# A change to a kernel

A Trainium2 kernel in raw Bass. Each change is traced through the code before it is run; then its result is given, and at the end why.

## The inputs

From the reference program:

~~~python
D_MODEL = 1024
BATCH = 1
SEQ = 512
DEPTH = 2
N_MIXERS = 2
EPS = 1e-6
SSM_EXPAND = 2
SSM_D_INNER = SSM_EXPAND * D_MODEL
SSM_HEAD_DIM = 64
SSM_HEADS = SSM_D_INNER // SSM_HEAD_DIM
SSM_GROUPS = 8
SSM_HEADS_PER_GROUP = SSM_HEADS // SSM_GROUPS
SSM_STATE = 128
SSM_CONV = 4
SSM_CHUNK = 128
SSM_BC_DIM = SSM_GROUPS * SSM_STATE
SSM_CONV_DIM = SSM_D_INNER + 2 * SSM_BC_DIM
SSM_IN_DIM = SSM_D_INNER + SSM_CONV_DIM + SSM_HEADS
ATT_HEAD_DIM = 64
ATT_Q_HEADS = D_MODEL // ATT_HEAD_DIM
ATT_KV_HEADS = 4
ATT_GQA = ATT_Q_HEADS // ATT_KV_HEADS
ATT_WIDTH = ATT_Q_HEADS * ATT_HEAD_DIM
ATT_KV_WIDTH = ATT_KV_HEADS * ATT_HEAD_DIM
ATT_IN_DIM = 2 * ATT_WIDTH + 2 * ATT_KV_WIDTH
WINDOW = 128
ATT_BLOCK = 128
ROPE_THETA = 500000.0
ROPE_DIM = ATT_HEAD_DIM // 4
N_SSM_LAYERS = (DEPTH + 1) // 2
N_ATT_LAYERS = DEPTH // 2
N_META = 16
BLOCK_Q = 128
ROPE_THETA_2 = 10000.0
RMS_EPS = 1e-6
DA_HEADS = 8
DA_HEAD_DIM = 64
DSA_HEADS = 16
DSA_HEAD_DIM = 64
IDX_HEADS = 8
def setup_inputs(seed=0):
    out = dict(first_inputs(seed))
    for name, value in second_inputs(seed + 1).items():
        if name != "x":
            out[name + "_2"] = value
    return out
def setup_inputs(seed=0):
    import zlib
    import numpy as np
    out = dict(_drawn_inputs(seed))
    spreads = {}
    factors = {'att_sinks': 5.256,
     'da_norm_2': 3.997,
     'da_lambda_q1_2': 8.0,
     'da_lambda_k1_2': 3.408,
     'da_lambda_q2_2': 2.951,
     'da_subln_2': 5.237,
     'dsa_norm_2': 6.074,
     'dsa_idx_k_norm_2': 8.0,
     'ffn_norm_2': 4.202,
     'ffn_conv_b_2': 4.296}
    for name, (base, spread) in spreads.items():
        noise = np.random.default_rng([zlib.crc32(name.encode()), seed]).standard_normal(out[name].shape)
        drawn = base * np.exp(spread * noise) if base else spread * noise
        out[name] = __import__('jax').numpy.asarray(drawn.astype(out[name].dtype))
    for name, factor in factors.items():
        out[name] = (out[name] * factor).astype(out[name].dtype)
    return out
~~~

## The kernel

This version passes the check below. Parts that the changes do not touch are left out, as marked.

~~~python
import concourse.bass as bass
from concourse import mybir
from contextlib import ExitStack
import numpy as np
F32 = mybir.dt.float32
F32R = mybir.dt.float32r
BF16 = mybir.dt.bfloat16
I32 = mybir.dt.int32
ACT = mybir.ActivationFunctionType
ALU = mybir.AluOpType
AX = mybir.AxisListType
P = 128
DM = 1024
KT = DM // P
SEQ = 512
# ... lines 16 to 21 left out
GROUPS = 8
CHUNKS = SEQ // P
SSM_HEADS = 32
RPG = SSM_HEADS // GROUPS
# ... lines 26 to 30 left out
TILES = [(a, min(P, T2 - a)) for a in range(0, T2, P)]
LAMBDA_INIT = 0.2
V_PRE, V_POST, V_GATE, V_CB = 0, 16, 32, 48
V_DA, V_DSA, V_FFN, V_FIN, V_SUB, V_IDX = 80, 88, 96, 112, 120, 121
V_CW = P
# ... lines 36 to 52 left out
    before = np.where(np.arange(P)[None] > np.arange(P)[:, None], 0, NEG).astype(np.float32)
# ... lines 54 to 60 left out
def wait(eng, sem, value):
    if not isinstance(value, int) or value > 0:
        eng.wait_ge(sem, value)
class Steps:
    def __init__(self, sem):
        self.sem, self.per, self.base, self.k = sem, 0, 0, 0
    def begin(self, i):
        self.base, self.k = i * self.per, 0
    def mark(self, ins):
        ins.then_inc(self.sem, 1)
        self.k += 1
    def settle(self, eng):
        eng.wait_ge(self.sem, self.base + self.k)
    def end(self):
        self.per = self.per or self.k
        assert self.per == self.k
class Stream:
    def __init__(self, iterations, units, kt, source, dmas=1):
        self.iterations, self.units, self.kt, self.source, self.dmas = iterations, units, kt, source, dmas
        self.depth = 3 if units % 3 == 0 else 2
        self.slots, self.pre = [2 * d * kt * P for d in range(self.depth)], 0
        assert iterations == 1 or units % self.depth == 0
    def after(self, i, u, d):
        u += d
        if u >= self.units:
            i, u = i + 1, u - self.units
        return None if isinstance(i, int) and i >= self.iterations else (i, u)
class Core:
    def __init__(self, nc, a, out, ctx):
        self.nc, self.a, self.out, self.ctx = nc, a, out, ctx
        sb = self.sb
# ... lines 92 to 96 left out
        self.wide, self.wide_parts = self.two_names("wide", [P, FT, T2])
# ... lines 98 to 112 left out
        self.dexp = sb("dexp", [P, 16])
        self.nsink = sb("nsink", [P, 16])
        self.wdt = sb("wdt", [P, KT, SSM_HEADS])
        self.ps = ctx.enter_context(nc.psum_tensor("ps", [P, 8, 512], F32))
# ... lines 117 to 123 left out
        self.acc, self.sq, self.rstd = sb("norm_acc", [P, T2]), sb("norm_sq", [P, T2]), sb("norm_rstd", [P, T2])
        names = ("high", "low", "squared", "accumulated", "summed", "rstd_steps", "post_steps", "normalised")
        self.nsem = {x: self.sem("norm_" + x) for x in names}
        self.ncount = {x: 0 for x in names}
# ... lines 128 to 131 left out
    def sb(self, name, shape, dt=F32, ctx=None):
        return (ctx or self.ctx).enter_context(self.nc.sbuf_tensor(name, shape, dt))
    def sem(self, name):
        return self.ctx.enter_context(self.nc.semaphore(name))
    def col(self, c):
        return self.vec[:, c:c + 1] if isinstance(c, int) else self.vec[:, bass.ds(c, 1)]
# ... lines 138 to 142 left out
    def load(self, sp, st, i, u, refill=False):
# ... lines 144 to 150 left out
        st.base = list(self.loads)
        st.first = self.split
# ... lines 153 to 166 left out
    def high(self, act, st, at):
        if at is None:
            return
        i, u = at
        act.wait_ge(self.loaded[u], st.base[u] + 16 * st.dmas * (i + 1))
        self.nc.scalar.activation(self.part(st, u, 0), self.slot(u, st.kt), ACT.Copy).then_inc(self.w_high, 1)
# ... lines 173 to 178 left out
    def low_on_vector(self, dve, st, at):
        if at is None:
            return
        i, u = at
        dve.wait_ge(self.w_high, st.first + st.units * i + u + 1)
        self.nc.vector.tensor_tensor(self.part(st, u, 1), self.slot(u, st.kt), self.part(st, u, 0).bitcast(F32), ALU.subtract).then_inc(self.w_low, 1)
# ... lines 185 to 193 left out
    def product(self, st, u, out, x, start=True, stop=True, before=None, tiles=None):
# ... lines 195 to 207 left out
        self.k, self.kt, self.x, self.high, self.low = k, kt, x, high, low
# ... lines 209 to 213 left out
        k.nc.scalar.activation(self.high(f), self.x(f), ACT.Copy).then_inc(k.nsem["high"], 1)
    def dve(self, dve, f):
        k = self.k
        dve.wait_ge(k.nsem["high"], self.base["high"] + f + 1)
# ... lines 218 to 228 left out
def setup(k, first, tables):
    nc, a, ps = k.nc, k.a, k.ps
    with ExitStack() as ctx:
        def sb(n, s, d=F32):
            return k.sb(n, s, d, ctx)
# ... lines 234 to 268 left out
        with nc.Block() as block:
            @block.sync
            def _(sp):
                sp.dma_start(k.cst[:, 0:P], const[:, 0:P]).then_inc(s_ident, 16)
                for j, c in enumerate((0, DM // 2)):
                    sp.dma_start(xin[:, :, c:c + DM // 2], a["x"][0, :, c:c + DM // 2].rearrange("(t p) d -> p t d", p=P)).then_inc(s_x[j], 16)
                sp.dma_start(meta[:], a["meta_tokens_2"]).then_inc(s_x[1], 16)
                for dst, src in rows:
                    sp.dma_start(dst, src).then_inc(s_row, 16)
                sp.dma_start(k.cst[:, P:], const[:, P:]).then_inc(s_cst, 16)
                for u in range(first.units):
                    k.load(sp, first, 0, u)
            @block.gpsimd
            def _(pool):
                pool.dma_start(k.wdt[:], cols(a["ssm_w_in"][0], 0, KT, 6144, SSM_HEADS)).then_inc(s_small, 16)
                for dst, src in small:
                    pool.dma_start(dst, src).then_inc(s_small, 16)
                pool.dma_start(tables.posi, a["positions"].to_broadcast([P, SEQ])).then_inc(s_small, 16)
                pool.wait_ge(s_small, 16 * (2 + len(small)))
                pool.wait_ge(s_cst, 16)
            @block.tensor
            def _(pe):
# ... lines 291 to 306 left out
            def _(act):
                for f in range(KT):
                    act.wait_ge(s_xfree, f + 1)
                    act.wait_ge(ns["accumulated"], f + 1)
                    nc.scalar.activation(k.sq[:, 0:SEQ], k.res[:, f, META:T2], ACT.Square).then_inc(ns["squared"], 1)
            @block.vector
            def _(dve):
                steps = Steps(k.sem("setup_steps"))
                def do(ins):
                    steps.mark(ins)
                    steps.settle(dve)
# ... lines 318 to 326 left out
                        nc.vector.tensor_tensor(k.acc[:, 0:SEQ], k.acc[:, 0:SEQ], k.sq[:, 0:SEQ], ALU.add).then_inc(ns["accumulated"], 1)
# ... lines 328 to 357 left out
        def do(ins):
            steps.mark(ins)
            steps.settle(dve)
# ... lines 361 to 386 left out
class Norm:
# ... lines 388 to 400 left out
    def sum_over_partitions(self, T, bank, x, first=True, last=True):
# ... lines 402 to 424 left out
        nc.scalar.activation(self.view(k.sq, T), total, ACT.Ln, scale=1.0 / (self.kt * P), bias=k.eps[:]).then_inc(n["rstd_steps"], 1)
# ... lines 426 to 442 left out
    def high(self, act):
        if self.spread:
            for f in range(self.kt):
                act.wait_ge(self.k.nsem["normalised"], self.base["normalised"] + f + 1)
                self.spread.act(act, f)
    def dve(self, dve):
        nc, k, n, at = self.k.nc, self.k, self.k.nsem, self.base
        dve.wait_ge(n["rstd_steps"], at["rstd_steps"] + 2)
        if self.post:
            y, gain, res, tmp, _ = self.post
            for f in range(self.kt):
                if f >= 2:
                    dve.wait_ge(n["post_steps"], at["post_steps"] + 2 * f - 2)
                nc.vector.scalar_tensor_tensor(tmp[:, f % 2, :], y(f), k.col(gain + f), k.rstd[:, 0:SEQ], ALU.mult, ALU.mult).then_inc(n["post_steps"], 1)
                dve.wait_ge(n["post_steps"], at["post_steps"] + 2 * f + 1)
                nc.vector.tensor_tensor(res(f), res(f), tmp[:, f % 2, :], ALU.add).then_inc(n["post_steps"], 1)
            dve.wait_ge(n["rstd_steps"], at["rstd_steps"] + 4)
# ... lines 460 to 466 left out
class StepSizes:
# ... lines 468 to 498 left out
    def act_split(self, act):
        act.wait_ge(self.k.tables_loaded, 16 * 10)
        self.k.nc.scalar.activation(self.w_hi[:], self.k.wdt[:], ACT.Copy).then_inc(self.s_split, 1)
    def act_rows(self, act):
        act.wait_ge(self.s_pe, 1)
        self.k.nc.scalar.activation(self.rows[:], self.k.ps[0:SSM_HEADS, 2, :], ACT.Copy).then_inc(self.s_rows, 1)
    def act_prefix_rows(self, act):
        act.wait_ge(self.s_pe, 3)
        self.k.nc.scalar.activation(self.rows[:], self.k.ps[0:SSM_HEADS, 2, :], ACT.Copy).then_inc(self.s_rows, 1)
    def act_softplus(self, act):
        nc = self.k.nc
        act.wait_ge(self.steps.sem, 3)
        nc.scalar.activation(self.e[:], self.e[:], ACT.Exp, scale=-1.0).then_inc(self.s_act, 1)
        act.wait_ge(self.steps.sem, 4)
        nc.scalar.activation(self.big[:], self.u[:], ACT.Ln).then_inc(self.s_act, 1)
    def act_decays(self, act):
        nc, dts = self.k.nc, self.dts
        act.wait_ge(self.steps.sem, 15)
        nc.scalar.activation(dts[:, 3, :, :], self.e[:], ACT.Exp).then_inc(self.s_act, 1)
        nc.scalar.activation(dts[:, 4, :, :], self.k.ps[:, 4, 0:self.n].rearrange("p (c h) -> p c h", c=CHUNKS), ACT.Exp).then_inc(self.s_act, 1)
    def dve_split(self, dve):
        dve.wait_ge(self.s_split, 1)
        self.k.nc.vector.tensor_tensor(self.w_lo[:], self.k.wdt[:], self.w_hi[:].bitcast(F32), ALU.subtract).then_inc(self.s_split, 1)
    def dve(self, dve, st):
        k, n, dts, steps = self.k, self.n, self.dts, self.steps
        raw, e, u, r, big = self.raw, self.e, self.u, self.r, self.big
        def do(ins):
            steps.mark(ins)
            steps.settle(dve)
# ... lines 528 to 544 left out
        do(v.scalar_tensor_tensor(dts[:, 2, :, :], raw[:], 0.0, r[:], ALU.max, ALU.add))
        do(v.tensor_copy(u[:], dts[:, 2, :, :]))
        do(v.tensor_tensor(dts[:, 0, :, :], u[:], head(3), ALU.mult))
        k.low_on_vector(dve, st, (0, 4))
        dve.wait_ge(self.s_pe, 3)
        pre, tot = (k.ps[:, b, 0:n].rearrange("p (c h) -> p c h", c=CHUNKS) for b in (3, 4))
        do(v.tensor_copy(dts[:, 1, :, :], pre))
        do(v.tensor_tensor(e[:], tot, dts[:, 1, :, :], ALU.subtract))
        dve.wait_ge(self.s_act, 4)
def ssm(k, st, nxt, pre, tables):
    nc, ps = k.nc, k.ps
    v = nc.vector
    with ExitStack() as ctx:
        def sb(n, s, d=F32):
            return k.sb("ssm_" + n, s, d, ctx)
        u, cw, cv, zs = k.wide[:, 16:20, 0:3 + SEQ], sb("conv", [P, 4, SEQ]), sb("xbc", [P, 4, SEQ]), k.wide[:, 20:22, 0:SEQ]
        gs = sb("group", [P, 5 * CHUNKS, RPG])
        xt, xd, bt = sb("xdt", [P, 2 * P]), sb("xend", [P, 2 * P]), sb("btok", [P, P])
        cbm, seg, mm = sb("cb", [P, P]), sb("seg", [P, RPG, P]), sb("m", [P, RPG, P])
        ebc, cs = sb("ebc", [P, RPG, P]), sb("cs", [P, RPG, P])
# ... lines 565 to 578 stand in the diff
        k.ncount["squared"] += 2 * GROUPS
# ... lines 580 to 585 stand in the diff
                def prefix(s, c, refill=True):
                    if refill:
                        sp.wait_ge(sem["seg"], 4 * s + c - 3)
                        sp.sem_inc(k.granted, 1)
                        if c:
                            sp.wait_ge(sem["ebc"], 3 * s + c - 3)
                            sp.sem_inc(k.granted, 1)
                    src = scratch[bass.ds(RPG * s, RPG), c * P:(c + 1) * P].unsqueeze(0).to_broadcast([P, RPG, P])
                    sp.dma_start(bc[:, c], src).then_inc(s_bc[c], 16)
                def refills(i, s, again=True):
                    for u in range(st.units):
# ... lines 597 to 603 left out
                with sp.Fori(2, GROUPS) as i:
                    refills(i, i - 1)
                for c in range(CHUNKS):
                    prefix(GROUPS - 1, c)
                sp.wait_ge(k.w_low, st.first + st.units * st.iterations)
                for u in range(nxt.units):
                    k.load(sp, nxt, 0, u)
            @block.tensor
            def _(pe):
                def piece(i, p):
                    k.split_ready(pe, st, i, p)
                    wait(pe, sem["lin_free"], 6 * i + p - 1)
                    first = isinstance(i, int) and i == p == 0
                    k.product(st, p, ps[:, p % 2, :], k.hx(0, SEQ), before=(lambda f: pre.ready(pe, f)) if first else None).then_inc(sem["lin_done"], 1)
# ... lines 618 to 625 stand in the diff
                        m = nc.tensor.transpose(TR[:, q * P:(q + 1) * P], cv[:, q, t], k.ident)
                    m.then_inc(sem["tr"], 1)
                    wait(pe, sem["cbm"], n)
                    nc.tensor.matmul(CB[:, 0:P], cv[:, 2, t], cv[:, 3, t], start=True, stop=True).then_inc(sem["cb"], 1)
                def out(s, c):
                    n = 4 * s + c
                    wait(pe, sem["m"], n + 1)
                    if c == 0:
                        wait(pe, sem["gate"], 2 * s)
                    else:
                        wait(pe, sem["state"], 3 * s + c)
                        wait(pe, sem["cs"], 3 * s + c)
                    for r in range(RPG):
                        o = Y[r // 2][64 * (r % 2):64 * (r % 2) + 64, c * P:(c + 1) * P]
                        m = nc.tensor.matmul(o, xt[:, 64 * r:64 * r + 64], mm[:, r, :], start=True, stop=c == 0)
                        if c:
                            m = nc.tensor.matmul(o, hs[:, 64 * r:64 * r + 64], cs[:, r, :], start=False, stop=True)
                    if c < CHUNKS - 1:
                        wait(pe, sem["bt"], n + 1)
                        wait(pe, sem["xd"], n + 1)
                        m = nc.tensor.matmul(S[:, 0:2 * P], bt[:], xd[:], start=True, stop=True)
                    m.then_inc(sem["y"], 1)
                def step(i, lin=True, scan=True):
                    for p in range(6):
                        if lin:
                            piece(i, p)
                        if not scan and p == 0:
                            dt.pe_raw(pe)
                        if not scan and p == 1:
                            dt.pe_tokens(pe)
                        if not scan and p == 2:
                            dt.pe_sums(pe)
                        if scan:
                            if 1 <= p <= 4:
                                out(i - 1, p - 1)
                            if p <= 3:
                                prep(i - 1, p)
                pre.pe(pe)
                step(0, scan=False)
                step(1)
                with pe.Fori(2, GROUPS) as i:
                    step(i)
# ... lines 668 to 746 stand in the diff
            @block.vector
            def _(dve):
                def do(ins):
# ... lines 750 to 769 stand in the diff
                    wait(dve, sem["y"], n)
                    x4 = xt[:].rearrange("p (r d) -> p r d", r=RPG)
                    v.tensor_tensor(x4, TR[:, 0:2 * P].rearrange("p (r d) -> p r d", r=RPG),
# ... lines 773 to 847 stand in the diff
        k.ncount["normalised"] -= KT
        self.k, self.gain, self.st, self.last, self.waiting = k, gain, st, last, waiting
        self.s_free, self.freed, self.low_on_vector = s_free, freed, low_on_vector
        self.spread = Spread(k, KT, None, lambda f: k.h_parts[:, f, :], lambda f: k.h_parts[:, KT + f, :])
    def high(self, act, f):
        k = self.k
        k.nc.scalar.activation(self.spread.high(f), k.res[:, f, :], ACT.Copy, scale=k.col(self.gain + f)).then_inc(k.nsem["high"], 1)
    def low(self, dve, f):
        k, s = self.k, self.spread
        dve.wait_ge(k.nsem["high"], s.base["high"] + f + 1)
        k.nc.vector.scalar_tensor_tensor(s.low(f), k.res[:, f, :], k.col(self.gain + f), s.high(f).bitcast(F32),
                                         ALU.mult, ALU.subtract).then_inc(k.nsem["low"], 1)
    def square(self, act, f):
        k = self.k
        k.nc.scalar.activation(k.sq[:], k.res[:, f, :], ACT.Square).then_inc(k.nsem["squared"], 1)
    def add(self, dve, f):
        k, n, at = self.k, self.k.nsem, self.norm.base
        dve.wait_ge(n["squared"], at["squared"] - KT + f + 1)
        k.nc.vector.tensor_tensor(k.acc[:], k.acc[:], k.sq[:], ALU.add).then_inc(n["accumulated"], 1)
        dve.wait_ge(n["accumulated"], at["accumulated"] - KT + f + 1)
    def act(self, act):
        k, st = self.k, self.st
# ... lines 870 to 877 left out
        k, st = self.k, self.st
# ... lines 879 to 883 left out
    def rstd_ready(self, dve):
        dve.wait_ge(self.k.nsem["rstd_steps"], self.norm.base["rstd_steps"] + 2)
# ... lines 886 to 888 left out
def project(k, name, st, nxt, ksplit, x, parts, T, store, stored, pre=None, given=None, gain=None, low_on_vector=True):
    nc, ps = k.nc, k.ps
    hs = halves(T)
# ... lines 892 to 899 left out
    b_sq, b_acc = k.ncount["squared"], k.ncount["accumulated"]
    k.ncount["squared"] += tiles * st.iterations
    k.ncount["accumulated"] += 1 + tiles * st.iterations
# ... lines 903 to 907 left out
    after = None if gain is None else Deferred(k, gain, nxt, s_free, per * st.iterations + b_done, lambda dve: take(dve, st.iterations - 1, tiles - 1),
                                               nxt.pre, low_on_vector)
    with nc.Block() as block:
        @block.sync
        def _(sp):
            k.stream(sp, st, nxt)
        @block.tensor
        def _(pe):
# ... lines 916 to 937 left out
        def _(act):
            def step(i):
                for u in range(st.units):
                    tile, part = divmod(u, ksplit)
                    end = i == st.iterations - 1 and tile == tiles - 1 if after else False
                    if part == ksplit - 1:
                        if end:
                            return
                        act.wait_ge(s_free, per * i + b_done + (tile + 1) * len(hs))
# ... lines 947 to 957 left out
                            nc.scalar.activation(k.sq[:, 0:T], stored(tiles * i + tile), ACT.Square).then_inc(n["squared"], 1)
# ... lines 959 to 977 left out
        def _(dve):
# ... lines 979 to 990 left out
            def step(i):
                for t in range(tiles):
                    end = i == st.iterations - 1 and t == tiles - 1 if after else False
# ... lines 994 to 1009 left out
                    dve.wait_ge(n["squared"], tiles * i + b_sq + t + 1)
                    nc.vector.tensor_tensor(k.acc[:, 0:T], k.acc[:, 0:T], k.sq[:, 0:T], ALU.add).then_inc(n["accumulated"], 1)
                    dve.wait_ge(n["accumulated"], tiles * i + b_acc + t + 2)
# ... lines 1013 to 1020 left out
def swa(k, st, nxt, pre):
    nc, ps = k.nc, k.ps
    v = nc.vector
    with ExitStack() as ctx:
        def sb(n, s, d=F32):
            return k.sb("swa_" + n, s, d, ctx)
        raw, rop = sb("raw", [P, 3, SEQ]), sb("roped", [P, 3, SEQ])
        vT, vt, gate = sb("vT", [P, SEQ]), sb("v", [P, 4, 64]), k.wide[:, 8:16, 0:SEQ]
# ... lines 1029 to 1032 left out
        sem = {x: k.sem("swa_" + x) for x in (
            "lin_done", "lin_free", "rot", "rope", "vtr", "v", "s", "nm", "exp", "es", "pn", "t", "pt", "pv", "out")}
        steps = Steps(k.sem("swa_steps"))
        S = ps[:, 2:4, :].rearrange("p b (x j) -> p (b x) j", x=2)
# ... lines 1037 to 1041 left out
        with nc.Block() as block:
            @block.sync
            def _(sp):
                k.stream(sp, st, nxt)
            @block.tensor
            def _(pe):
                def piece(i, q):
                    k.split_ready(pe, st, i, q)
                    wait(pe, sem["lin_free"], 6 * i + q - 1)
                    first = isinstance(i, int) and i == q == 0
                    k.product(st, q, ps[:, q % 2, :], k.hx(0, SEQ), before=(lambda f: pre.ready(pe, f)) if first else None).then_inc(sem["lin_done"], 1)
                def rot(s, q):
                    pe.wait_ge(sem["lin_free"], 6 * s + order[q] + 1)
# ... lines 1055 to 1060 left out
                    pe.wait_ge(sem["lin_free"], 6 * s + 2)
# ... lines 1062 to 1125 left out
            def _(act):
                def evict(i, q):
                    act.wait_ge(sem["lin_done"], 6 * i + q + 1)
# ... lines 1129 to 1132 left out
                        nc.scalar.activation(raw[:, order.index(q), :], src, ACT.Copy).then_inc(sem["lin_free"], 1)
                    elif q == 1:
                        wait(act, sem["vtr"], i)
                        nc.scalar.activation(vT[:], src, ACT.Copy).then_inc(sem["lin_free"], 1)
                    else:
                        nc.scalar.activation(gate[:, bass.ds(2 * i + q - 4, 1), :].rearrange("p a t -> p (a t)"), src, ACT.Silu).then_inc(sem["lin_free"], 1)
# ... lines 1139 to 1156 left out
                def step(i, lin=True, att=True):
                    s = i - 1
                    for q in range(6):
                        if att:
                            if q == 2:
                                vtok(s)
                                exps(s, 0)
                            if q >= 3:
                                store_pt(s, q - 3)
                                exps(s, q - 2)
                        if lin:
                            evict(i, q)
                    if att:
                        store_pt(s, 3)
# ... lines 1171 to 1179 left out
            def _(dve):
                def do(ins):
                    steps.mark(ins)
                    steps.settle(dve)
# ... lines 1184 to 1188 left out
                        dve.wait_ge(sem["lin_free"], 6 * s + order[q] + 1)
# ... lines 1190 to 1211 left out
                    dve.wait_ge(sem["lin_free"], 6 * s + 6)
# ... lines 1213 to 1223 left out
def pairs(k, name, st, nxt, diff, pre=None, mb=None, vall=None, head=None):
    sync_first, pool_first, pe_first, act_first, dve_first = head or (lambda engine: None,) * 5
    nc, ps = k.nc, k.ps
# ... lines 1227 to 1236 left out
    with ExitStack() as ctx:
        def sb(n, s, d=F32):
            return k.sb(f"{name}_{n}", s, d, ctx)
# ... lines 1240 to 1249 left out
        sem = {x: k.sem(f"{name}_{x}") for x in (
            "lin_done", "lin_free", "cos", "rot", "rope", "v", "s", "nm", "exp", "pn", "t", "pt", "pv", "o") + (
            ("vtr", "osq", "oss", "rstd", "out", "turn") if diff else ())}
        steps = Steps(k.sem(name + "_steps"))
        S = ps[:, 2:6, :].rearrange("p (c x) j -> p c (x j)", c=2)
# ... lines 1255 to 1258 left out
        with nc.Block() as block:
            @block.sync
            def _(sp):
                sync_first(sp)
                k.stream(sp, st, nxt)
            @block.gpsimd
            def _(pool):
                pool_first(pool)
                if not diff:
                    k.low_all(pool, st)
            @block.tensor
            def _(pe):
# ... lines 1271 to 1275 left out
                        wait(pe, sem["lin_free"], NP * i + q - 1)
# ... lines 1277 to 1279 left out
                        m.then_inc(sem["lin_done"], 1)
                def rot(s, q):
                    if q == 0:
                        pe.wait_ge(sem["lin_free"], NP * s + NP)
# ... lines 1284 to 1316 left out
                def trans(s, n):
                    _, nq = TILES[n]
# ... lines 1319 to 1334 left out
                def pv(s, n):
                    _, nq = TILES[n]
# ... lines 1337 to 1348 left out
                def squares(s):
                    pe.wait_ge(sem["osq"], s + 1)
                    for b in range(2):
                        m = nc.tensor.matmul(ps[:, 6 + b, 0:HALF], k.ones, osq[:, b * HALF:(b + 1) * HALF], start=True, stop=True)
                    m.then_inc(sem["oss"], 1)
# ... lines 1354 to 1409 left out
            def _(act):
                act_first(act)
                def evict(i, q):
                    u, b = divmod(q, 2)
                    act.wait_ge(sem["lin_done"], NP * i + q + 1)
                    if u < 2:
                        wait(act, sem["rot"], 2 * i - 1 + u if not isinstance(i, int) or i else 0)
                        wait(act, sem["cos"], 2 * i - 1 + u if not isinstance(i, int) or i else 0)
                        dst = raw[:, u, b * HALF:(b + 1) * HALF]
                    else:
                        wait(act, sem["vtr"], i)
                        dst = vT[:, b * HALF:(b + 1) * HALF]
                    nc.scalar.activation(dst, ps[:, b, 0:HALF], ACT.Copy).then_inc(sem["lin_free"], 1)
# ... lines 1423 to 1440 left out
                def store_pt(s, n):
                    _, nq = TILES[n]
# ... lines 1443 to 1467 left out
                def squares(s):
                    act.wait_ge(sem["o"], 5 * s + 5)
                    nc.scalar.activation(osq, head(s), ACT.Square).then_inc(sem["osq"], 1)
# ... lines 1471 to 1518 left out
            def _(dve):
                dve_first(dve)
                def do(ins):
                    steps.mark(ins)
                    steps.settle(dve)
# ... lines 1524 to 1530 left out
                        dve.wait_ge(sem["lin_free"], NP * s + 2 * q + 2)
# ... lines 1532 to 1577 left out
def index(k, st, vst, nxt, pre, mb, vall, ctx):
    nc, ps, a = k.nc, k.ps, k.a
    v = nc.vector
    NH = 8
    def sb(n, s, d=F32):
        return k.sb("idx_" + n, s, d, ctx)
# ... lines 1584 to 1728 left out
    def dve_program(dve):
        def do(ins):
            steps.mark(ins)
            steps.settle(dve)
        pre.dve(dve)
        pre.rstd_ready(dve)
        def evict(dst, j):
            for b in range(2):
                dve.wait_ge(s_free, 2 * j)
                dve.wait_ge(s_done, 2 * j + b + 1)
                v.tensor_tensor(dst[:, b * HALF:(b + 1) * HALF], ps[:, b, 0:HALF], k.rstd[:, b * HALF:(b + 1) * HALF], ALU.mult).then_inc(s_free, 1)
# ... lines 1740 to 1779 left out
def ffn_up(k, name, l, st, nxt, pre, ctx):
    nc, ps = k.nc, k.ps
# ... lines 1782 to 1796 left out
    def tap(act, i, x):
        t = 2 * i + x // 2 + FT * (x % 2)
        act.wait_ge(s_free, 8 * i + 2 * x + 2)
        nc.scalar.activation(cc[:, x, :], u[:, x, 0:T2], ACT.Identity, scale=k.col(w0 + t), bias=k.col(w2 + 2 * FT + t)).then_inc(s_tap, 1)
    def silu(act, i, y):
        act.wait_ge(s_conv, 4 * i + 2 * y + 1)
        nc.scalar.activation(cc[:, 2 * y, :], cc[:, 2 * y, :], ACT.Silu).then_inc(s_silu, 1)
    def high(act, i, y):
        act.wait_ge(s_out, 2 * i + y + 1)
        spread.act(act, 2 * i + y)
    def evict(dve, i, x):
        for b in range(2):
            dve.wait_ge(s_done, 8 * i + 2 * x + b + 1)
            v.tensor_tensor(u[:, x, 2 + b * HALF:2 + (b + 1) * HALF], ps[:, 2 + (2 * x + b) % 4, 0:HALF], k.rstd[:, b * HALF:(b + 1) * HALF],
                            ALU.mult).then_inc(s_free, 1)
    def conv(dve, i, x):
        t = 2 * i + x // 2 + FT * (x % 2)
        dve.wait_ge(s_free, 8 * i + 2 * x + 2)
        dve.wait_ge(s_tap, 4 * i + x + 1)
        acc = cc[:, x, :]
        v.scalar_tensor_tensor(acc, u[:, x, 1:1 + T2], k.col(w0 + 2 * FT + t), acc, ALU.mult, ALU.add).then_inc(s_mid, 1)
        dve.wait_ge(s_mid, 4 * i + x + 1)
        v.scalar_tensor_tensor(acc, u[:, x, 2:2 + T2], k.col(w2 + t), acc, ALU.mult, ALU.add).then_inc(s_conv, 1)
# ... lines 1820 to 1823 left out
    with nc.Block() as block:
        @block.sync
        def _(sp):
            k.stream(sp, st, nxt)
        @block.tensor
        def _(pe):
            def step(i):
                for x in range(4):
                    k.split_ready(pe, st, i, x)
                    for b in range(2):
                        wait(pe, s_free, 8 * i + 2 * x + b - 3)
                        head = isinstance(i, int) and x == b == 0
                        k.product(st, x, ps[:, 2 + (2 * x + b) % 4, 0:HALF], k.hx(b * HALF, HALF),
                                  before=(lambda f: pre.spread.ready(pe, f)) if head else None).then_inc(s_done, 1)
                        if head:
                            pre.norm.pe(pe)
            step(0)
            with pe.Fori(1, st.iterations) as i:
                step(i)
        @block.scalar
        def _(act):
# ... lines 1845 to 1870 left out
        def _(dve):
# ... lines 1872 to 1920 left out
def finish(k, pre):
    nc, ps = k.nc, k.ps
    with ExitStack() as ctx:
        o = k.sb("out_tok", [P, 4, DM], F32, ctx)
        s_t, s_c, s_out = k.sem("fin_transposed"), k.sem("fin_copied"), k.sem("out_stored")
        with nc.Block() as block:
            @block.tensor
            def _(pe):
                pre.pe(pe)
                for t in range(4):
                    for g in range(2):
                        for f in range(4):
                            if t == 0:
                                pre.ready(pe, 4 * g + f)
                            m = nc.tensor.transpose(ps[:, 2 * t + g, f * P:(f + 1) * P],
                                                    k.h[:, KT + 4 * g + f, META + t * P:META + (t + 1) * P], k.ident)
                    m.then_inc(s_t, 1)
            @block.scalar
            def _(act):
                pre.act(act)
                for t in range(4):
                    act.wait_ge(s_t, t + 1)
                    nc.scalar.activation(o[:, t, :].rearrange("p (b n) -> p b n", b=2), ps[:, 2 * t:2 * t + 2, :], ACT.Copy).then_inc(s_c, 1)
            @block.vector
            def _(dve):
                pre.dve(dve)
            @block.sync
            def _(sp):
                for t in range(4):
                    sp.wait_ge(s_c, t + 1)
                    sp.dma_start(k.out[0, t * P:(t + 1) * P, :], o[:, t, :]).then_inc(s_out, 16)
                sp.wait_ge(s_out, 64)
# ... lines 1953 to 1957 left out
        def one(w, kt, col, row=lambda i, u: 0):
# ... lines 1959 to 1981 left out
        S = {
            "ssm": Stream(GROUPS, 6, KT, one(w_in, KT, ssm_col)),
            "ssm_out": split(a["ssm_w_out"][0], KT, 2),
            "swa": Stream(KV, 6, KT, swa_unit, dmas=2),
            "swa_out": split(a["att_w_out"][0], KT),
            "da": Stream(8, 3, KT, one(w_da, KT, lambda i, u: i * P + u * DM)),
# ... lines 1988 to 2013 left out
                def _(sp):
                    sp.dma_start(dump, k.res[:]).then_inc(s, 16)
                    sp.wait_ge(s, 16)
# ... lines 2017 to 2097 left out
~~~

## The check

Each version is built for the chip and then run in the instruction-level simulator with its race detector on. The run must end, and the outputs must be finite and agree with the reference within bounds. A version can fail by a data race, a semaphore race, a deadlock, NaN or inf, wrong values, a read of memory that it has not written, or a refusal by the build. The simulator fills memory that was never written with NaN and refuses most reads of bytes that still belong to an earlier tile.

## Change 1, to the kernel above

~~~diff
--- before.py
+++ after.py
@@ -565,14 +565,14 @@
         bc = sb("prefix", [P, CHUNKS, RPG, P])
         scratch = nc.dram_tensor("prefix_rows", (SSM_HEADS, SEQ), F32, kind="Internal").ap()
         s_stored, s_bc = k.sem("ssm_prefix_stored"), [k.sem(f"ssm_prefix_loaded{c}") for c in range(CHUNKS)]
-        hs, ht, yg = sb("state", [P, 2 * P]), sb("statet", [P, 2 * P]), sb("yg", [P, 2, SEQ])
+        hs, ht, yg = sb("state", [P, 2 * P]), sb("statet", [P, 2 * P]), sb("yg", [P, SEQ])
         sem = {x: k.sem("ssm_" + x) for x in (
-            "lin_done", "lin_free", "conv", "silu", "group", "tr", "cb", "xt", "xd", "cbm", "seg", "m",
+            "lin_done", "lin_free", "tap", "conv", "silu", "group", "tr", "cb", "xt", "xd", "cbm", "seg", "m",
             "bt", "ebc", "dec", "cs", "y", "state", "gate")}
         steps, conv_steps = Steps(k.sem("ssm_steps")), Steps(k.sem("ssm_conv_steps"))
         dts = sb("dts", [P, 5, CHUNKS, SSM_HEADS])
         dt = StepSizes(k, dts, ctx)
-        sqg = sb("squares", [P, SEQ])
+        sqg = sb("squares", [P, 2, SEQ])
         n = k.nsem
         b_acc, b_sq = k.ncount["accumulated"], k.ncount["squared"]
         k.ncount["accumulated"] += 1 + 2 * GROUPS
@@ -580,6 +580,10 @@
         TR, CB, Y, S = ps[:, 2, :], ps[:, 3, :], (ps[:, 5, :], ps[:, 6, :]), ps[:, 7, :]
         def scal(q, c, r=None):
             return gs[:, q * CHUNKS + c, :] if r is None else gs[:, q * CHUNKS + c, r:r + 1]
+        def tile_of(s, q):
+            return (2 * s, 2 * s + 1, 16 + s, 24 + s)[q]
+        def gated(s, j):
+            return k.wide[:, bass.ds(2 * s + j, 1), 0:SEQ].rearrange("p a t -> p (a t)")
         with nc.Block() as block:
             @block.sync
             def _(sp):
@@ -618,8 +622,6 @@
                 def prep(s, c):
                     n, t = 4 * s + c, slice(c * P, (c + 1) * P)
                     wait(pe, sem["silu"], 4 * s + 4)
-                    if c == 0:
-                        pe.wait_ge(sem["group"], s + 2)
                     wait(pe, sem["xt"], n)
                     wait(pe, sem["bt"], n)
                     for q in range(3):
@@ -668,79 +670,74 @@
                 step(GROUPS, lin=False)
             @block.scalar
             def _(act):
-                def evict(i, p):
+                def keep(i, p):
                     act.wait_ge(sem["lin_done"], 6 * i + p + 1)
+                    wait(act, sem["conv"], 4 * i - 3 + p if not isinstance(i, int) or i else 0)
+                    nc.scalar.activation(u[:, p, 3:3 + SEQ], ps[:, p % 2, :], ACT.Copy).then_inc(sem["lin_free"], 1)
                     k.high(act, st, st.after(i, p, st.depth))
-                    if p < 4:
-                        wait(act, sem["conv"], 4 * i - 3 + p if not isinstance(i, int) or i else 0)
-                        nc.scalar.activation(u[:, p, 3:3 + SEQ], ps[:, p % 2, :], ACT.Copy).then_inc(sem["lin_free"], 1)
-                    else:
-                        wait(act, sem["gate"], 2 * i)
-                        nc.scalar.activation(zs[:, p - 4, :], ps[:, p % 2, :], ACT.Silu).then_inc(sem["lin_free"], 1)
+                def tap(i, p):
+                    tile = tile_of(i, p)
+                    act.wait_ge(sem["lin_free"], 6 * i + p + 1)
+                    nc.scalar.activation(cw[:, p, :], u[:, p, 0:SEQ], ACT.Identity, scale=k.col(V_CW + tile),
+                                         bias=k.col(V_CB + tile)).then_inc(sem["tap"], 1)
+                def gates_in(i, j):
+                    act.wait_ge(sem["lin_done"], 6 * i + 5 + j)
+                    k.high(act, st, st.after(i, 4 + j, st.depth))
+                    wait(act, sem["gate"], 2 * i - 1 + j if not isinstance(i, int) or i else 0)
+                    nc.scalar.activation(zs[:, j, :], ps[:, j, :], ACT.Silu).then_inc(sem["lin_free"], 1)
+                def silus(s):
+                    wait(act, sem["gate"], 2 * s)
+                    for q in (2, 3, 0, 1):
+                        act.wait_ge(sem["conv"], 4 * s + q + 1)
+                        nc.scalar.activation(cv[:, q, :], cw[:, q, :], ACT.Silu).then_inc(sem["silu"], 1)
+                def squares(s):
+                    for j in range(2):
+                        act.wait_ge(sem["gate"], 2 * s + j + 1)
+                        wait(act, n["accumulated"], 2 * s + b_acc + j)
+                        nc.scalar.activation(sqg[:, j, :], gated(s, j), ACT.Square).then_inc(n["squared"], 1)
+                def decay(s, c):
+                    act.wait_ge(sem["seg"], 4 * s + c + 1)
+                    nc.scalar.activation(seg[:], seg[:], ACT.Exp).then_inc(sem["dec"], 1)
                 def chunk(s, c):
-                    n = 4 * s + c
-                    act.wait_ge(sem["xt"], n + 1)
-                    wait(act, sem["y"], n)
+                    act.wait_ge(sem["xt"], 4 * s + c + 1)
+                    wait(act, sem["y"], 4 * s + c)
                     nc.scalar.activation(bt[:], TR[:, 2 * P:3 * P], ACT.Copy).then_inc(sem["bt"], 1)
-                    act.wait_ge(sem["seg"], n + 1)
-                    nc.scalar.activation(seg[:], seg[:], ACT.Exp).then_inc(sem["dec"], 1)
-                    if c:
-                        wait(act, sem["cs"], 3 * s + c - 1)
-                        act.wait_ge(s_bc[c], 16 * s + 16)
-                        nc.scalar.activation(ebc[:], bc[:, c], ACT.Exp).then_inc(sem["ebc"], 1)
+                    if c < CHUNKS - 1:
+                        decay(s, c + 1)
+                        wait(act, sem["cs"], 3 * s + c)
+                        act.wait_ge(s_bc[c + 1], 16 * s + 16)
+                        nc.scalar.activation(ebc[:], bc[:, c + 1], ACT.Exp).then_inc(sem["ebc"], 1)
                 def step(i, lin=True, scan=True):
                     if scan:
-                        wait(act, sem["gate"], 2 * (i - 1))
-                        for q in (2, 3, 0, 1):
-                            act.wait_ge(sem["conv"], 4 * (i - 1) + q + 1)
-                            nc.scalar.activation(cv[:, q, :], cw[:, q, :], ACT.Silu).then_inc(sem["silu"], 1)
-                    for p in range(6):
+                        gates_in(i - 1, 1)
+                        decay(i - 1, 0)
+                    for p in range(1, 5):
                         if lin:
-                            evict(i, p)
-                        if not scan and p == 0:
+                            keep(i, p - 1)
+                        if not scan and p == 1:
                             dt.act_rows(act)
-                        if not scan and p == 1:
+                        if not scan and p == 2:
                             dt.act_softplus(act)
-                        if not scan and p == 2:
+                        if not scan and p == 3:
                             dt.act_prefix_rows(act)
                             dt.act_decays(act)
-                        if scan and p < 4:
-                            chunk(i - 1, p)
+                        if lin:
+                            tap(i, p - 1)
+                        if scan:
+                            chunk(i - 1, p - 1)
+                    if lin:
+                        gates_in(i, 0)
+                        silus(i)
+                    if scan:
+                        squares(i - 1)
                 k.high_first(act, st)
                 dt.act_split(act)
                 pre.act(act)
                 tables.act(act)
+                act.wait_ge(sem["group"], 1)
                 step(0, scan=False)
                 step(1)
                 with act.Fori(2, GROUPS - 1) as i:
-                    step(i)
-                step(GROUPS - 1)
-                step(GROUPS, lin=False)
-            @block.gpsimd
-            def _(pool):
-                def scaled_c(s, c):
-                    pool.wait_ge(sem["ebc"], 3 * s + c)
-                    wait(pool, sem["y"], 4 * s + c)
-                    nc.gpsimd.tensor_tensor(cs[:], ebc[:], cv[:, 3:4, c * P:(c + 1) * P].to_broadcast([P, RPG, P]),
-                                            ALU.mult).then_inc(sem["cs"], 1)
-                def squares(s):
-                    for j in range(2):
-                        pool.wait_ge(sem["gate"], 2 * s + j + 1)
-                        nc.gpsimd.tensor_tensor(sqg[:], yg[:, j, :], yg[:, j, :], ALU.mult).then_inc(n["squared"], 1)
-                        pool.wait_ge(n["squared"], 2 * s + b_sq + j + 1)
-                        nc.gpsimd.tensor_tensor(k.acc[:, 0:SEQ], k.acc[:, 0:SEQ], sqg[:], ALU.add).then_inc(n["accumulated"], 1)
-                        pool.wait_ge(n["accumulated"], 2 * s + b_acc + j + 2)
-                def step(i, lin=True, scan=True):
-                    if scan:
-                        for p in range(1, CHUNKS):
-                            scaled_c(i - 1, p)
-                        squares(i - 1)
-                pool.wait_ge(n["rstd_steps"], k.ncount["rstd_steps"])
-                nc.gpsimd.memset(k.acc[:], 0.0).then_inc(n["accumulated"], 1)
-                pool.wait_ge(n["accumulated"], b_acc + 1)
-                step(0, scan=False)
-                step(1)
-                with pool.Fori(2, GROUPS - 1) as i:
                     step(i)
                 step(GROUPS - 1)
                 step(GROUPS, lin=False)
@@ -750,20 +747,21 @@
                     steps.mark(ins)
                     steps.settle(dve)
                 def conv(s, q):
-                    tile = (2 * s, 2 * s + 1, 16 + s, 24 + s)[q]
-                    dve.wait_ge(sem["lin_free"], 6 * s + q + 1)
-                    wait(dve, sem["silu"], 4 * s)
+                    tile = tile_of(s, q)
+                    dve.wait_ge(sem["tap"], 4 * s + q + 1)
                     acc = cw[:, q, :]
-                    def do(ins):
-                        conv_steps.mark(ins)
-                        conv_steps.settle(dve)
-                    do(v.tensor_scalar(acc, u[:, q, 0:SEQ], k.col(V_CW + tile), k.col(V_CB + tile), ALU.mult, ALU.add))
                     for j in range(1, 4):
                         ins = v.scalar_tensor_tensor(acc, u[:, q, j:j + SEQ], k.col(V_CW + 32 * j + tile), acc, ALU.mult, ALU.add)
                         if j < 3:
-                            do(ins)
+                            conv_steps.mark(ins)
+                            conv_steps.settle(dve)
                         else:
                             ins.then_inc(sem["conv"], 1)
+                def distances(s, c):
+                    dve.wait_ge(s_bc[c], 16 * s + 16)
+                    for r in range(RPG):
+                        ins = v.tensor_scalar(seg[:, r, :], bc[:, c, r, :], scal(1, c, r), 0.0, ALU.subtract, ALU.min)
+                    ins.then_inc(sem["seg"], 1)
                 def chunk(s, c):
                     n, b4 = 4 * s + c, [P, RPG, 64]
                     dve.wait_ge(sem["tr"], n + 1)
@@ -773,75 +771,82 @@
                                     scal(2, c).unsqueeze(2).to_broadcast(b4), ALU.mult).then_inc(sem["xt"], 1)
                     dve.wait_ge(sem["cb"], n + 1)
                     v.tensor_tensor(cbm[:], CB[:, 0:P], k.tri, ALU.mult).then_inc(sem["cbm"], 1)
+                    if c:
+                        carry(s, c - 1)
                     dve.wait_ge(sem["xt"], n + 1)
                     v.tensor_tensor(xd[:].rearrange("p (r d) -> p r d", r=RPG), x4,
                                     scal(3, c).unsqueeze(2).to_broadcast(b4), ALU.mult).then_inc(sem["xd"], 1)
-                    dve.wait_ge(s_bc[c], 16 * s + 16)
-                    for r in range(RPG):
-                        ins = v.tensor_scalar(seg[:, r, :], bc[:, c, r, :], scal(1, c, r), 0.0, ALU.subtract, ALU.min)
-                    ins.then_inc(sem["seg"], 1)
                     dve.wait_ge(sem["dec"], n + 1)
                     dve.wait_ge(sem["cbm"], n + 1)
                     v.tensor_tensor(mm[:], seg[:], cbm[:].unsqueeze(1).to_broadcast([P, RPG, P]), ALU.mult).then_inc(sem["m"], 1)
+                    if c:
+                        dve.wait_ge(sem["ebc"], 3 * s + c)
+                        v.tensor_tensor(cs[:], ebc[:], cv[:, 3:4, c * P:(c + 1) * P].to_broadcast([P, RPG, P]), ALU.mult).then_inc(sem["cs"], 1)
+                    if c < CHUNKS - 1:
+                        dve.wait_ge(sem["m"], n + 1)
+                        distances(s, c + 1)
                 def carry(s, c):
-                    n, b4 = 4 * s + c, [P, RPG, 64]
-                    if c == CHUNKS - 1:
-                        return
                     if c:
+                        dve.wait_ge(sem["state"], 3 * s + c)
                         do(v.tensor_tensor(ht[:].rearrange("p (r d) -> p r d", r=RPG), hs[:].rearrange("p (r d) -> p r d", r=RPG),
-                                           scal(4, c).unsqueeze(2).to_broadcast(b4), ALU.mult))
-                        dve.wait_ge(sem["y"], n + 1)
+                                           scal(4, c).unsqueeze(2).to_broadcast([P, RPG, 64]), ALU.mult))
                         v.tensor_tensor(hs[:], ht[:], S[:, 0:2 * P], ALU.add).then_inc(sem["state"], 1)
                     else:
-                        dve.wait_ge(sem["y"], n + 1)
                         v.tensor_copy(hs[:], S[:, 0:2 * P]).then_inc(sem["state"], 1)
-                    dve.wait_ge(sem["state"], 3 * s + c + 1)
                 def gate(s):
                     dve.wait_ge(sem["y"], 4 * s + 4)
                     dve.wait_ge(sem["lin_free"], 6 * s + 6)
                     for j in range(2):
-                        wait(dve, n["squared"], 2 * s + j - 1 + b_sq if not isinstance(s, int) or s else 0)
-                        do(v.scalar_tensor_tensor(yg[:, j, :], cv[:, j, :], k.dexp[:, bass.ds(2 * s + j, 1)], Y[j], ALU.mult, ALU.add))
-                        do(v.tensor_tensor(yg[:, j, :], yg[:, j, :], zs[:, j, :], ALU.mult))
-                        v.tensor_copy(k.wide[:, bass.ds(2 * s + j, 1), 0:SEQ].rearrange("p a t -> p (a t)"), yg[:, j, :]).then_inc(sem["gate"], 1)
-                def step(i, lin=True, scan=True):
+                        wait(dve, sem["gate"], 2 * s + j)
+                        do(v.scalar_tensor_tensor(yg[:], cv[:, j, :], k.dexp[:, bass.ds(2 * s + j, 1)], Y[j], ALU.mult, ALU.add))
+                        v.tensor_tensor(gated(s, j), yg[:], zs[:, j, :], ALU.mult).then_inc(sem["gate"], 1)
+                def add_squares(s):
+                    for j in range(2):
+                        dve.wait_ge(n["squared"], 2 * s + b_sq + j + 1)
+                        v.tensor_tensor(k.acc[:, 0:SEQ], k.acc[:, 0:SEQ], sqg[:, j, :], ALU.add).then_inc(n["accumulated"], 1)
+                        dve.wait_ge(n["accumulated"], 2 * s + b_acc + j + 2)
+                def step(i, lin=True, scan=True, squares=True):
+                    if lin:
+                        conv_steps.begin(i)
                     if scan:
                         steps.begin(i - 1)
                         v.tensor_copy(gs[:], dts[:].rearrange("p q c h -> p (q c) h")[:, :, bass.ds(RPG * (i - 1), RPG)]).then_inc(sem["group"], 1)
                         dve.wait_ge(sem["group"], i + 1)
-                    if lin:
-                        conv_steps.begin(i)
-                    for p in range(4):
+                        distances(i - 1, 0)
+                        if lin:
+                            k.low_on_vector(dve, st, (i, 2))
+                        if squares:
+                            add_squares(i - 2)
+                    for p in range(1, 5):
                         if scan:
-                            chunk(i - 1, p)
+                            chunk(i - 1, p - 1)
                         if lin:
-                            conv(i, p)
-                            if scan or p >= 2:
-                                k.low_on_vector(dve, st, st.after(i, p, st.depth))
-                        if scan:
-                            carry(i - 1, p)
-                    if lin:
-                        conv_steps.end()
-                        k.low_on_vector(dve, st, st.after(i, 4, st.depth))
+                            conv(i, p - 1)
+                            if scan or p >= 3:
+                                k.low_on_vector(dve, st, st.after(i, p - 1, st.depth))
                     if scan:
                         gate(i - 1)
                         steps.end()
                     if lin:
-                        k.low_on_vector(dve, st, st.after(i, 5, st.depth))
+                        conv_steps.end()
+                        k.low_on_vector(dve, st, st.after(i, 4, st.depth))
                 v.memset(u[:, :, 0:3], 0.0).then_inc(sem["group"], 1)
                 dve.wait_ge(sem["group"], 1)
                 for p in range(st.depth):
                     k.low_on_vector(dve, st, (0, p))
                 dt.dve_split(dve)
                 pre.dve(dve)
+                v.memset(k.acc[:], 0.0).then_inc(n["accumulated"], 1)
+                dve.wait_ge(n["accumulated"], b_acc + 1)
                 tables.dve(dve)
                 dt.dve(dve, st)
                 step(0, scan=False)
-                step(1)
+                step(1, squares=False)
                 with dve.Fori(2, GROUPS - 1) as i:
                     step(i)
                 step(GROUPS - 1)
                 step(GROUPS, lin=False)
+                add_squares(GROUPS - 1)
 class Deferred:
     def __init__(self, k, gain, st, s_free, freed, last, waiting, low_on_vector):
         self.norm = Norm(k, lambda f: k.res[:, f, :], KT, T2, gain, None)
~~~

### Trace

1. The hunks in order.
 - Allocations: `yg` shrinks to [P, SEQ] and `sqg` grows to [P, 2, SEQ]. A semaphore `tap` is added. Space is neutral: 2 KiB less and 2 KiB more per partition.
 - Helpers `tile_of` and `gated` are added; `gated` names `k.wide` tiles 0..15.
 - PE `prep` loses its wait on `group`.
 - ACT: `evict` becomes `keep`, `tap` and `gates_in`. `silus` moves to the step's end, `squares` is new, and `decay` and `ebc` run one chunk ahead.
 - The Pool block (cs product, squares, memset of `k.acc`) is deleted.
 - DVE: `conv` loses its first tap, `distances` runs one chunk ahead, and `carry(s, c-1)` moves into chunk c. It also gains the cs product, the adds and the memset.

2. Removed PE wait. `group >= s + 2` held `prep(0,0)`, which writes banks 2 and 3, behind StepSizes. DVE reads banks 3 and 4 in `dt.dve` with settled `do` calls, before `conv(0,*)`. ACT reads bank 2 in `act_prefix_rows` before `silus(0)`. PE still waits silu >= 4, which needs conv 4. Both readers are finished by then.

3. Accumulator start. Pool used to wait for `rstd_steps`. `v.memset(k.acc[:], 0.0)` now follows `pre.dve`, whose printed wait is `rstd_steps` base + 2. The first rstd step reads the partition sum, so PE has read `acc` by then. `accumulated` reaches b_acc+1 and is waited for.

4. Convolution, i=0. ACT waits group >= 1 (the pads), `keep(0,0)` writes u and gives lin_free 1, and `tap(0,0)` waits lin_free 1. DVE waits tap 1, then j=1, 2, 3 with settles after the first two. `conv_steps` makes 8 marks an iteration, and `begin(i)` gives base 8i. At i=3, p=2, `keep` waits conv 4*3-3+2=11, which is conv(2,2) (4*2+3=11). Does `tap(i)` overwrite `cw` while a silu reads it? `silus(i-1)` precedes on ACT's strict FIFO, and `tap` waits on the completion of a later `keep`. `silus` also waited conv 4s+4, so DVE's writes are finished. The arithmetic is still u*w+b. `ACT.Identity` with column scale and bias is a form that `ffn_up` also uses. Who fills `k.vec` for V_CW is in omitted lines.

5. Gate inputs. `gates_in(i,0)` waits lin_done 6i+5 and reads bank 0; j=1 waits 6i+6 and reads bank 1. PE `piece(i+1,0)` waits lin_free 6i+5 and `piece(i+1,1)` waits 6i+6, so both banks are free. `zs[j]` is guarded by gate 2i-1+j, the end of gate(i-1,j). At i=0 both are skipped.

6. Weight order. ACT highs: (i,3), (i,4), (i,5), (i+1,0) in `keep`, (i+1,1) in `gates_in(i,0)`, and (i+1,2) at the next step's start. DVE lows follow the same order, with `(i, 2)` taken after `distances(i-1,0)`. Step 0 has (0,3) presumably and (0,4) visibly in `dt.dve`, then (0,5), (1,0), (1,1); step 1 starts with (1,2). At i=7 `after(7,3)` and beyond are None, so the last is (7,5), total 48, as SP expects.

7. Does SP close a cycle? `prefix(i-1,c)` waits seg of (i-2,c) and ebc of (i-2,c). Both now occur in step i-1, at the latest at p=3, before `keep(i-1,3)` needs load (i,0). Loads (i,u) for u other than 2 need lows made in earlier DVE steps, or (i-1,3..5) in step i-1 itself. Low (i-1,2) is in step i-1 after `distances(i-2,0)`, which needs only the already queued `prefix(i-2,0)`. No cycle is seen wherever the hidden lines place the prefixes within `refills`.

8. Chunks, s=0. DVE `distances(0,0)` gives seg 1; ACT `decay(0,0)` gives dec 1. DVE chunk 0: tr 1, xt 1, cb 1, cbm 1, xd 1, m 1; it waits m 1, then `distances(0,1)` overwrites `seg` only after mm has read it. ACT chunk 0: xt 1, bt 1, seg 2, dec 2, ebc 1. DVE chunk 1: y >= 1, xt 2, `carry(0,0)` reads S after y 1 and gives state 1; m 2; ebc >= 1, cs 1. PE `out(0,1)` waits m 2, state 1 and cs 1. ACT's next ebc waits cs 1. Chunk 3 gives cs 3, state 3 and no further distances. For s=5, c=2, n=22: `carry(5,1)` waits state 16, and state becomes 17, which `out(5,2)` expects. All counts agree.

9. Overwrites in a chunk. `xt`, `xd`, `mm`, `cs` and `hs` are last read by PE `out` of the previous chunk, and `wait(dve, sem["y"], n)` stands at the top. Bank 2 is read by DVE, then by ACT after xt n+1; PE returns after xt n and bt n. Bank 3 returns after cbm n. Bank 7 returns after state 3s+c. `ht` is settled before `hs` is rewritten. Every cross-engine reader is named by a wait.

10. Cross-engine progress at step i. PE `piece(i,2)` needs low (i,2), made before chunk 0, and lin_free 6i+1, from the first `keep`. `piece(i,3)` needs low (i,3), after `conv(i,0)`, whose tap ACT issues before its chunk. ACT then waits seg 4s+2, made at DVE's chunk tail, which needs only `prep(i-1,0)`. At the tail `gate(i-1)` needs y 4i and lin_free 6i, both earlier; `silus(i)` then passes gate 2i. The loop advances.

11. `gate`. Single `yg`: j=1 waits gate 2s+1, so the product reading `yg` has ended. The `do` on Y is settled before the gate increment, which frees banks 5 and 6 for `out(s+1,0)`. Marks per iteration: two from carry (c=1, 2) and two from gate, 4, constant. `silus(s+1)` waits gate 2(s+1), so `cv` has been fully read.

12. Squares. add(s,j) makes `accumulated` b_acc+2s+j+2. `squares(s)` waits b_acc+2s+j, which is add(s-1,j): the last reader of `sqg[j]`. DVE at step i adds squares of i-2: step 1 skips, steps 2..8 add 0..6, and the tail adds 7. That is 16 adds and 16 squares, matching `ncount`. ACT's `squares(i-1)` ends step i and needs adds made at DVE's start of step i, so no cycle.

13. Weighing. Nothing breaks on the printed lines. The riskiest new access is ACT's `tap` on `cw`, in place between an earlier silu and DVE's updates. `act.wait_ge(sem["lin_free"], 6 * i + p + 1)` with `act.wait_ge(sem["conv"], 4 * s + q + 1)` closes it. The remaining doubt is ACT reading `k.vec` earlier than DVE used to, where the filling lines are omitted. The forecast is a pass.

Verdict before the run: it passes the check (chance of passing: 86 in 100).

### Result

The version passed the check. It also gave the right result on a Trainium2 chip.

## Why change 1 passed

A near version failed with a data race:

~~~text
PsumBankConflict: PSUM bank conflict (core 0): Activation READ(ps) and the earlier DVE READ(ps) both use PSUM bank 2, partitions 0-31, and nothing orders them: the earlier instruction is DVE instruction #107 and engine Activation is only synchronized with DVE instructions through #105.
Prior Instruction I-1893 : DVE TensorTensor wait:S[ssm_tr]>=1 out=[dt.float32@ssm_xdt_set:[[256, 128], [1, 256]]] in=[dt.float32@ps_set+1024:[[4096, 128], [1, 256]], dt.float32@ssm_group_set+32:[[80, 128], [1, 4], [0, 64]]] op=AluOpType.mult  update:S[ssm_xt]++1
[cut]
~~~

From that version to this one:

~~~diff
--- before.py
+++ after.py
@@ -700,5 +700,5 @@
                     nc.scalar.activation(seg[:], seg[:], ACT.Exp).then_inc(sem["dec"], 1)
                 def chunk(s, c):
-                    act.wait_ge(sem["tr"], 4 * s + c + 1)
+                    act.wait_ge(sem["xt"], 4 * s + c + 1)
                     wait(act, sem["y"], 4 * s + c)
                     nc.scalar.activation(bt[:], TR[:, 2 * P:3 * P], ACT.Copy).then_inc(sem["bt"], 1)
@@ -798,4 +798,5 @@
                     dve.wait_ge(sem["lin_free"], 6 * s + 6)
                     for j in range(2):
+                        wait(dve, sem["gate"], 2 * s + j)
                         do(v.scalar_tensor_tensor(yg[:], cv[:, j, :], k.dexp[:, bass.ds(2 * s + j, 1)], Y[j], ALU.mult, ALU.add))
                         v.tensor_tensor(gated(s, j), yg[:], zs[:, j, :], ALU.mult).then_inc(sem["gate"], 1)
~~~

The easiest place to break is PSUM bank 2, `TR`. PE writes three transposes there; DVE reads columns 0 to 255 to make `xt`, and ACT reads `TR[:, 2 * P:3 * P]` to make `bt`. The columns differ but the bank and quadrants do not. The rule is the PSUM page's: two engines on one bank and 32-partition quadrant collide, read against read included.

What orders them is ACT's `act.wait_ge(sem["xt"], 4 * s + c + 1)`, met only when DVE's product has finished. PE returns to the bank after `xt` n and `bt` n.

The near version had `sem["tr"]` there, so the same PE increment released both readers. Its message names exactly this pair: an Activation READ of `ps` against DVE #107, a TensorTensor that waits `S[ssm_tr]>=1` and updates `ssm_xt`, with Activation synchronized with DVE only through #105.

The other differing line, `wait(dve, sem["gate"], 2 * s + j)`, makes j=1 wait until the product reading the single `yg` has ended before overwriting it. No printed run isolates its absence, so what that alone would do is not run.

The trace in hindsight. The forecast was right. Step 9 decided it: bank 2 is read "by DVE, then by ACT after xt n+1". Step 11 closes the reuse of `yg` with gate 2s+1. Step 13 nevertheless ranked `tap` on `cw` as riskiest; the near run points to bank 2.

Step 10 is false in "which needs only prep(i-1,0)": DVE's chunk tail also waits `dve.wait_ge(sem["dec"], n + 1)`, so it needs ACT's `decay(i-1, 0)`. ACT issues that earlier, so no cycle follows.

The other counts hold: conv 11, state 16 to 17, 4 marks, 16 adds. Step 3 rested on left-out norm lines, step 7 on left-out `refills` lines, and steps 4 and 13 left the filling of `k.vec` open. The pass settles these for the check.

To carry over. When reads of one PSUM bank are split or moved between ACT and DVE, check that one reader waits on the other's completion semaphore and not merely on the PE write that feeds both, even where the columns are disjoint.
